# A change to a kernel

A Trainium2 kernel in raw Bass. Each change is traced through the code before it is run; then its result is given, and at the end why.

## The inputs

From the reference program:

~~~python
D_MODEL = 1024
BATCH = 1
SEQ = 1024
DEPTH = 1
D_MIX = 2 * D_MODEL
D_A = D_MIX // 2
D_B = D_MIX - D_A
A_GROUPS = 8
A_GROUP_DIM = D_A // A_GROUPS
A_CHUNK = 128
B_HEADS = 4
B_DK = D_B // 2 // B_HEADS
B_DV = D_B // B_HEADS
B_GATE_RANK = 16
B_GATE_TAU = 16.0
B_CHUNK = 64
D_IN = 3 * D_A + 2 * B_HEADS * B_DK + 2 * D_B + B_GATE_RANK
EPS = 1e-6
_first_inputs = first_inputs
_narrow_inputs = first_inputs
D_PLE = 256
M_HEADS = 4
M_HEAD_DIM = 128
M_WIDTH = M_HEADS * M_HEAD_DIM
M_CONV = 5
M_CHUNK = 64
N_GATE = 4 * M_HEADS
A_HEADS = 8
A_KV_HEADS = 2
A_HEAD_DIM = 64
A_WIDTH = A_HEADS * A_HEAD_DIM
A_KV_WIDTH = A_KV_HEADS * A_HEAD_DIM
A_GROUP = A_HEADS // A_KV_HEADS
WINDOW = 128
A_BLOCK = 128
MIX_WIDTH = M_WIDTH + A_WIDTH
IN_WIDTH = 4 * M_WIDTH + N_GATE + A_WIDTH + 2 * A_KV_WIDTH
D_FF = ((-(-8 * D_MODEL // 3) + 255) // 256) * 256
ALPHA = (2 * DEPTH) ** 0.25
BETA = (8 * DEPTH) ** -0.25
LN_EPS = 1e-5
MH_EPS = 1e-6
_first_inputs_2 = second_inputs
def setup_inputs(seed=0):
    out = dict(first_inputs(seed))
    for name, value in second_inputs(seed + 1).items():
        if name != "x":
            out[name + "_2"] = value
    for name, value in third_inputs(seed + 2).items():
        if name != "x":
            out[name + "_3"] = value
    return out
def setup_inputs(seed=0):
    import zlib
    import numpy as np
    out = dict(_drawn_inputs(seed))
    spreads = {}
    factors = {}
    for name, (base, spread) in spreads.items():
        noise = np.random.default_rng([zlib.crc32(name.encode()), seed]).standard_normal(out[name].shape)
        drawn = base * np.exp(spread * noise) if base else spread * noise
        out[name] = __import__('jax').numpy.asarray(drawn.astype(out[name].dtype))
    for name, factor in factors.items():
        out[name] = (out[name] * factor).astype(out[name].dtype)
    return out
~~~

## The kernel

This version passes the check below. Parts that the changes do not touch are left out, as marked.

~~~python
import math
from contextlib import ExitStack
import concourse.bass as bass
from concourse import mybir
P = 128
S = 1024
HALF = 512
DT = 8
F32 = mybir.dt.float32
F32R = mybir.dt.float32r
ACT = mybir.ActivationFunctionType
ALU = mybir.AluOpType
# ... lines 13 to 20 left out
PLACES = {}
class Phase:
    def __init__(self, nc, name, side="left"):
        self.nc, self.name, self.side, self.stack, self.sems = nc, name, side, ExitStack(), []
# ... lines 25 to 34 left out
    def sb(self, name, shape, dt=F32):
# ... lines 36 to 41 left out
        PLACES[got.name] = self.nc.sbuf_base - size if self.side == "left" else self.nc.sbuf_top
        return got
    def ps(self, name, shape, dt=F32):
        return self.stack.enter_context(self.nc.psum_tensor(f"{self.name}_{name}", shape, dt))
    def sem(self, name):
        self.sems.append(self.stack.enter_context(self.nc.semaphore(f"{self.name}_{name}")))
        return self.sems[-1]
# ... lines 49 to 53 left out
    def __init__(self, ph, name, KT, within=None, over=None):
# ... lines 55 to 62 left out
    def rows(self, k):
        return self.hi[:, k, :], self.lo[:, k, :]
class Ahead:
    def __init__(self, nc, ph, name, landed):
        self.tile, self.landed, self.count = ph.sb(name, [P, S]), landed, [16 * n for n in landed.used]
        self.raw = [self.tile[:, i * HALF:(i + 1) * HALF] for i in range(2)]
# ... lines 69 to 73 left out
    def wait(self, engine, i, count):
        engine.wait_ge(self.landed.sems[i], count[i])
class Landed:
    def __init__(self, ph):
        self.sems, self.used = [ph.sem(f"ahead_landed{i}") for i in range(2)], [0, 0]
def halves_of(w):
    return [w[:, i * HALF:(i + 1) * HALF] for i in range(2)]
# ... lines 81 to 83 left out
    for x, pair, k in blocks:
        nc.scalar.activation(pair.hi[:, k, :], x[:, k, :], ACT.Copy).then_inc(rounded, 1)
def split_low(nc, ve, blocks, rounded, split_done, done=0):
    for n, (x, pair, k) in enumerate(blocks):
# ... lines 88 to 90 left out
    def __init__(self, w, KT, rhs, NB, act=None, dve=None, late=None, pairs=False, pads=0):
        assert NB % 2 == 0 and NB >= 4
        self.w, self.KT, self.rhs, self.NB, self.J = w, KT, rhs, NB, NB // 2
        self.act, self.dve, self.late, self.pairs, self.pads = act, dve, late, pairs, pads
ASIDE_BLOCK = 10.9
def project_chain(nc, name, stages, splits=(), join=None, block_sum=None, lead_of=None, ahead=None, aside=None):
# ... lines 97 to 99 left out
    begin, acts, at, acted = [], [], 0, 0
# ... lines 101 to 107 left out
        raw = [ph.sb(f"raw{i}", [P, KT_MAX * P]) if ahead is None or i else ahead.tile for i in range(2)]
        fetched = list(ahead.count) if ahead is not None else None
        wh = [ph.sb(f"wh{i}", [P, KT_MAX * P], F32R) for i in range(2)]
        wl = [ph.sb(f"wl{i}", [P, KT_MAX * P], F32R) for i in range(2)]
        tmp = [ph.sb(f"tmp{i}", [P, S + 2 * pads]) for i in range(2)] if acted else [None] * 2
        conv = [ph.sb(f"conv{i}", [P, S]) for i in range(2)] if pads else [None] * 2
        space = ph.ps("space", [P, (2 if lead_of is None else 4) * S])
        acc = [space[:, i * S:(i + 1) * S] for i in range(2)]
# ... lines 116 to 123 left out
        rounded = ph.sem("rounded")
# ... lines 125 to 366 left out
                def _(pool):
                    weave(beside.sums(pool, nc.gpsimd))
            if join is not None:
                @block.gpsimd
                def _(pool):
                    pool.wait_ge(acc_ready, at)
                    join_blocks(nc.gpsimd, join, range(5, DT))
def join_blocks(engine, join, blocks):
    pair, x = join
# ... lines 376 to 390 left out
    return Stage(w, DT, rhs, NB, act=copy, dve=convolve, late=silu, pads=PAD)
def copy_stage(nc, w, rhs, NB, dst, func=ACT.Copy):
    return Stage(w, DT, rhs, NB, act=lambda n, acc, tmp: nc.scalar.activation(dst[:, n, :], acc[:], func))
def add_stage(nc, w, KT, rhs, NB, dst):
    return Stage(w, KT, rhs, NB, dve=lambda n, acc, tmp, conv: nc.vector.tensor_tensor(dst[:, n, :], dst[:, n, :], acc[:], ALU.add))
class Aside:
    def __init__(self, scalar=(), vector=None, tensor=None, sync=None):
        self.scalar, self.vector, self.tensor, self.sync = scalar, vector, tensor, sync
# ... lines 399 to 404 left out
        first = min(due, key=lambda i: (due[i], i))
# ... lines 406 to 408 left out
    def __init__(self, ph, name, pair, weights, takes, plan, slots=2, lead=8.0, ahead=None, fetched=False, after=None):
        self.nc, self.pair, self.weights, self.takes, self.plan, self.slots, self.lead = ph.nc, pair, weights, takes, plan, slots, lead
        self.ahead, self.first, self.next = ahead, list(ahead.count) if fetched else None, after
        self.raw = [ph.sb(f"{name}_raw{i}", [P, self.PIECE])[:] for i in range(2)] if ahead is None else ahead.raw
        self.wh = [ph.sb(f"{name}_wh{i}", [P, DT * P], F32R) for i in range(slots)]
        self.wl = [ph.sb(f"{name}_wl{i}", [P, DT * P], F32R) for i in range(slots)]
        self.acc = [ph.ps(f"{name}_acc{i}", [P, HALF]) for i in range(2)]
        self.landed = [ph.sem(f"{name}_landed{i}") for i in range(2)]
# ... lines 417 to 424 left out
        at = start + i * length / 4 - self.lead
# ... lines 426 to 430 left out
        for n, (b, i, cols) in enumerate(self.pieces()):
# ... lines 432 to 443 left out
        for n, (b, i, cols) in enumerate(self.pieces()):
# ... lines 445 to 458 left out
        for n, (b, i, cols) in enumerate(self.pieces()):
# ... lines 460 to 491 left out
    def __init__(self, ph, name, feed, taps_of, bias_of, out_of, before=None, slots=2):
        self.nc, self.feed, self.taps_of, self.bias_of, self.out_of, self.before, self.slots = ph.nc, feed, taps_of, bias_of, out_of, before, slots
        self.rows = [ph.sb(f"{name}_rows{i}", [P, S + 2 * PAD]) for i in range(slots)]
        self.padded = ph.sem(f"{name}_padded")
        self.tapped, self.smoothed = ph.sem(f"{name}_tapped"), ph.sem(f"{name}_smoothed")
        self.order = {}
# ... lines 498 to 511 left out
        for rows in self.rows:
# ... lines 513 to 551 left out
def out_projection(nc, name, w, mixes, x, block_sum, x_pair=None, ahead=None):
# ... lines 553 to 568 left out
    def __init__(self, nc, ph, name, consts, tables, banks, x, out, g, b, eps, centre_at, scale_at, scale_step, sums=None, free=(), sq=None, paired=True, second_at=0.0, rows=None, halves=(0, 1)):
        self.nc, self.consts, self.x, self.out, self.g, self.b, self.eps = nc, consts, x, out, g, b, eps
# ... lines 571 to 573 left out
        self.sums, self.free, self.second_at, self.halves = sums, free, second_at, halves
        self.sq = free[0].sq if free else sq or [ph.sb(f"{name}_sq{i}", [P, HALF]) for i in range(self.SQUARES)]
        self.rows = rows or [ph.sb(f"{name}_rows{h}", [DT // 2, P]) for h in range(2)]
        self.meaned = [ph.sem(f"{name}_meaned{h}") for h in range(2)]
        self.centred, self.squared, self.summed = (ph.sem(f"{name}_{what}") for what in ("centred", "squared", "summed"))
# ... lines 579 to 594 left out
        tile, before = self.sums
# ... lines 596 to 633 left out
        each = 2 if self.paired is not None else 1
# ... lines 635 to 687 left out
    def __init__(self, nc, ph, name, x, pair, at, step, ready, read=None):
        self.nc, self.x, self.pair, self.at, self.step, self.ready, self.read = nc, x, pair, at, step, ready, read
        self.rounded = ph.sem(f"{name}_rounded")
        self.low = [ph.sem(f"{name}_low{i}") for i in range(2)]
# ... lines 692 to 710 left out
    def wait(self, pe, h, k):
        pe.wait_ge(self.low[k % 2], DT // 2 * h + k // 2 + 1)
def norm_tables(nc, ph, consts, inside=None):
# ... lines 714 to 717 left out
    landed = ph.sem("tables_landed")
    def loads(sp):
        yield -41.0
        sp.dma_start(pick[:].rearrange("p a b -> p (a b)"), consts["pick_rows"]).then_inc(landed, 16)
        sp.dma_start(spread[:].rearrange("p a b -> p (a b)"), consts["spread_rows"]).then_inc(landed, 16)
    return (pick, spread, landed), loads
class Lead:
    def __init__(self, nc, ph, consts, bank, inside, x, pair, block_sum, g, b, first=None):
# ... lines 726 to 730 left out
        self.first, self.weights_at, self.wait = first, 12.6, self.split.wait
# ... lines 732 to 738 left out
    def sync(self, sp):
        return [self.table_loads(sp)] + ([self.first.loads(sp)] if self.first is not None else [])
# ... lines 741 to 750 left out
class Embedding:
    KT, AT, EACH = 2, 7.5, 3.7
    def __init__(self, nc, ph, bank, inside, w, source, base, pair):
        self.nc, self.bank, self.w, self.source, self.base, self.pair = nc, bank, w, source, base, pair
        C = self.KT * P
        self.raw = [inside(f"emb_raw{i}", [P, C], 3 * S + i * C) for i in range(2)]
        self.wh = [inside(f"emb_wh{i}", [P, C], 3 * S + (2 + i) * C, F32R) for i in range(2)]
        self.wl = [inside(f"emb_wl{i}", [P, C], 4 * S + i * C, F32R) for i in range(2)]
        self.p_landed, self.w_landed = [ph.sem(f"emb_p_landed{h}") for h in range(2)], [ph.sem(f"emb_w_landed{i}") for i in range(2)]
        self.p_high, self.p_low = ph.sem("emb_p_high"), ph.sem("emb_p_low")
        self.w_high, self.w_low = ph.sem("emb_w_high"), ph.sem("emb_w_low")
        self.ready, self.taken = [ph.sem(f"emb_ready{h}") for h in range(2)], [ph.sem(f"emb_taken{h}") for h in range(2)]
    def end(self):
        return self.AT + self.EACH * DT
# ... lines 765 to 840 left out
    def __init__(self, nc, name, KT, high, low):
        self.hi = nc.alloc_sbuf_tensor_at(f"{name}_hi", [P, KT, S], F32R, offset=high)
        self.lo = nc.alloc_sbuf_tensor_at(f"{name}_lo", [P, KT, S], F32R, offset=low)
# ... lines 844 to 872 left out
    def end(self, s, o):
        return self.at[self.pos[s, o] + 1]
# ... lines 875 to 898 left out
    def derived_at(self, n):
        if n < self.slots:
            return self.begin + self.step * n
        return max(self.plan.at[n - self.slots + 1] + 0.3, self.begin + self.step * n)
# ... lines 903 to 952 left out
class FastInputs:
    def __init__(self, nc, ph, plan, x, weights):
        self.nc, self.plan, self.weights = nc, plan, weights
        KQ = FAST_ROWS
# ... lines 957 to 969 left out
class FastLeadInputs:
# ... lines 971 to 988 left out
    def source(self, o, k):
        if o in ("B11", "B21"):
            return self.x[:, k if o == "B11" else FAST_ROWS + k, 0:HALF]
        return self.inputs.full[o][:, k]
# ... lines 993 to 1012 left out
    def lowering(self, o, ve):
        for k in range(FAST_ROWS):
# ... lines 1015 to 1026 left out
            if bias is None:
                done = self.nc.vector.tensor_tensor(self.inputs.low[o][:, k], self.source(o, k), high, ALU.subtract)
            else:
                done = self.nc.vector.scalar_tensor_tensor(out=self.inputs.low[o][:, k], in0=self.source(o, k), scalar=bias, in1=high,
# ... lines 1031 to 1077 left out
class FastHidden:
# ... lines 1079 to 1094 left out
    def loads(self, sp):
        for g in range(len(self.plan.blocks())):
# ... lines 1097 to 1099 left out
            source = self.hidden[g * P:(g + 1) * P, :].rearrange("p (h s) -> p h s", h=2)
# ... lines 1101 to 1113 left out
class FastProducts:
    BANKS = (0, 1, 6, 7, 4, 5, 2, 3)
    def __init__(self, nc, ph, plan, inputs, weights, hidden, space):
# ... lines 1117 to 1122 left out
    def bank(self, s, o):
        i = self.BANKS[self.plan.pos[s, o] % 8]
        return self.space[:, i * HALF:(i + 1) * HALF]
    def block(self, m):
        return self.space[:, m % 4 * S:(m % 4 + 1) * S]
    def ready(self, engine, s, o):
        engine.wait_ge(self.weights.used, self.plan.pos[s, o] + 1)
    def first(self, pe, lead_waits):
        for n, (s, o) in enumerate(self.plan.order[:self.plan.ups]):
            operand = FAST_INPUT[o]
            w, acc, high, low = n % self.weights.slots, self.bank(s, o), self.inputs.high[operand], self.inputs.low[operand]
            for k in range(FAST_ROWS):
# ... lines 1135 to 1144 left out
                wk = slice(k * P, (k + 1) * P)
# ... lines 1146 to 1149 left out
    def second(self, pe):
        for n in range(self.plan.ups, len(self.plan.order)):
# ... lines 1152 to 1162 left out
            for k in steps:
# ... lines 1164 to 1166 left out
                wk = slice((k - steps.start) * P, (k - steps.start + 1) * P)
# ... lines 1168 to 1173 left out
            last.then_inc(self.weights.used, 1)
    def adding(self, ve, out, first_ready):
# ... lines 1176 to 1192 left out
def fast_lead(nc, ph, inputs, space, consts, x, block_sum, g, scale_at, centre_at=(2.0, 7.0), banks=((0, 1), (4, 5), (6, 7)), step=1.0, halves=(0, 1)):
    def inside(label, shape, at, dt=F32):
        return nc.alloc_sbuf_tensor_at(f"{ph.name}_{label}", shape, dt, offset=PLACES[inputs.hi.name] + DT * 4 * HALF + 4 * at)
    tables, table_loads = norm_tables(nc, ph, consts, inside)
    bank = [space[:, i * HALF:(i + 1) * HALF] for i in range(8)]
    sq = [inside(f"sq{i}", [P, HALF], i * HALF) for i in range(RowNorm.SQUARES)]
    norm = RowNorm(nc, ph, "lead", consts, tables, tuple([bank[i] for i in pair] for pair in banks), x, x, g, None, 1e-5, centre_at, scale_at, step,
                   sums=(block_sum, None), sq=sq, halves=halves, rows=[inside(f"rows{h}", [DT // 2, P], 4 * S + HALF + (h + 1) * P) for h in range(2)])
# ... lines 1201 to 1208 stand in the diff
    def at(self, n):
        return self.begin + self.step * n
    def loads(self, sp, h):
        T = len(self.tiles)
        for n, rows in enumerate(self.sources):
# ... lines 1214 to 1219 stand in the diff
        for n in range(len(self.sources)):
            yield self.at(n) + 0.3 + 2 * self.each * (2 - h)
            sp.wait_ge(self.made, 4 * n + 2 + 2 * (1 - h))
            sp.dma_start(self.out[n][:, 2 * h:2 * h + 2, :], self.tiles[n % T][:, 2 * h:2 * h + 2, :]).then_inc(self.stored[n % T][h], 16)
    def sync(self, sp):
        return [self.loads(sp, 1), self.loads(sp, 0), self.stores(sp, 1), self.stores(sp, 0)]
    def wait(self, engine, count):
        T = len(self.tiles)
        for i in range(T):
            for sem in self.stored[i]:
                if i < count:
                    engine.wait_ge(sem, 16 * len(range(i, count, T)))
    def sums(self, engine, unit):
        T = len(self.tiles)
        for n in range(len(self.sources)):
            q11, q12, q21, q22 = (self.tiles[n % T][:, q, :] for q in range(4))
            yield self.at(n)
            engine.wait_ge(self.landed[n % T][1], 16 * (n // T) + 16)
            unit.tensor_tensor(q22, q21, q22, ALU.add).then_inc(self.made, 1)
            yield self.at(n) + self.each
            engine.wait_ge(self.landed[n % T][0], 16 * (n // T) + 16)
            engine.wait_ge(self.made, 4 * n + 1)
            unit.tensor_tensor(q21, q11, q21, ALU.subtract).then_inc(self.made, 1)
            yield self.at(n) + 2 * self.each
            engine.wait_ge(self.made, 4 * n + 2)
            unit.tensor_tensor(q11, q22, q11, ALU.subtract).then_inc(self.made, 1)
# ... lines 1246 to 1273 stand in the diff
        self.pairs, self.chunks = pairs, chunks
        self.order = [(s, o) for o in FAST_ORDER for s in range(self.OPEN)] + [(s, o) for s in range(self.OPEN, pairs) for o in FAST_ORDER]
        self.ups = len(self.order)
        self.order += [(pairs + FAST_ROWS * c + p, o) for c in range(chunks) for o in FAST_ORDER for p in range(FAST_ROWS)]
        self.pos = {step: n for n, step in enumerate(self.order)}
        self.at, at = [], 0.0
        for n in range(len(self.order)):
            at = max(at, starts.get(n, 0.0))
            self.at.append(at)
            at += self.ROW * FAST_ROWS
        self.at.append(at)
    def rows(self, s):
        return FAST_ROWS
    def chunk(self, s):
        return (s - self.pairs) // FAST_ROWS
    def end(self, s, o):
        return self.at[self.pos[s, o] + 1]
# ... lines 1291 to 1293 left out
class GatedPlan(SevenPlan):
    def __init__(self, pairs, sizes, starts):
# ... lines 1296 to 1307 left out
    def rows(self, s):
        return FAST_ROWS if s < self.pairs else self.sizes[self.chunk(s)] // 2
# ... lines 1310 to 1313 left out
class SevenWeights:
    RAW = 8
    def __init__(self, nc, ph, plan, source, slots, begin, step):
# ... lines 1317 to 1320 left out
        self.landed = [ph.sem(f"raw_landed{i}") for i in range(self.RAW)]
        self.high_done, self.low_done, self.used = (ph.sem(name) for name in ("high_done", "low_done", "used"))
    def derived_at(self, n):
        if n < self.slots:
            return self.begin + self.step * n
        return max(self.plan.at[n - self.slots + 1] + 0.3, self.begin + self.step * n)
    def loads(self, sp):
# ... lines 1328 to 1347 left out
class SevenChunks:
    def __init__(self, nc, ph, plan, inputs, kept, stored):
        self.nc, self.plan, self.inputs, self.kept, self.stored, self.used = nc, plan, inputs, kept, stored, inputs.weights.used
        self.landed = {o: ph.sem(f"chunk_landed_{o}") for o in FAST_PREPARED}
# ... lines 1352 to 1359 left out
    def loads(self, sp):
        for c, operand in self.order():
# ... lines 1362 to 1365 left out
            source = self.kept[operand][FAST_ROWS * c:FAST_ROWS * c + rows].rearrange("k p s -> p k s")
# ... lines 1367 to 1383 left out
    def __init__(self, summed, *args, **named):
        super().__init__(*args, **named)
        self.blocks_summed = summed
# ... lines 1387 to 1399 left out
    def __init__(self, nc, ph, plan, inputs, weights, space, tail=0):
        self.nc, self.plan, self.inputs, self.weights, self.space, self.tail = nc, plan, inputs, weights, space, tail
        self.read_by = {o: ph.sem(f"read_{o}") for o in FAST_ORDER}
    def round(self, n):
        return self.tail if n >= len(self.plan.order) - self.tail else 8
    def bank(self, s, o):
        n = self.plan.pos[s, o]
        i = self.BANKS[(n - self.round(n)) % 8]
        return self.space[:, i * HALF:(i + 1) * HALF]
    def ready(self, engine, s, o):
        engine.wait_ge(self.weights.used, self.plan.pos[s, o] + 1)
# ... lines 1411 to 1434 left out
    def __init__(self, nc, ph, plan, sources, quarter, slots, begin, step):
        super().__init__(nc, ph, plan, sources, slots, begin, step)
        self.quarter = quarter
        self.tile_landed = [ph.sem(f"tile_landed{i}") for i in range(self.TILES)]
# ... lines 1439 to 1441 left out
    def source(self, s, o):
        return super().source(s, o) if s < self.plan.pairs else self.tile(self.plan.pos[s, o])[1]
# ... lines 1444 to 1478 left out
    def __init__(self, nc, ph, tile, each, early):
        self.nc, self.tile, self.each, self.early, self.jobs = nc, tile, each, early, []
        self.landed, self.stored = ([ph.sem(f"side_{what}{h}") for h in range(2)] for what in ("landed", "stored"))
        self.made = ph.sem("side_made")
# ... lines 1483 to 1498 left out
    def sync(self, sp):
        return [self.loads(sp, False), self.loads(sp, True), self.stores(sp, False), self.stores(sp, True)]
    def wait(self, engine, jobs):
        for h in range(2):
            engine.wait_ge(self.stored[h], 16 * jobs)
# ... lines 1504 to 1516 left out
    def __init__(self, nc, ph, consts, tables, banks, x, out, g, source):
        super().__init__(nc, ph, "pre", consts, tables, (None,) + banks, x, out, g, None, 1e-6, (3.3, 13.6), (11.6, 21.4), 0.72, paired=False)
        self.source = source
        self.landed = [[ph.sem(f"x_landed{h}_{i}") for i in range(DT // 2)] for h in range(2)]
# ... lines 1521 to 1591 left out
            def _(pool):
                weave(split.lowering(pool, nc.gpsimd, 1))
# ... lines 1594 to 1908 left out
def linear_attention(nc, d, consts, cols, pair, logits, v, qk, ahead, after):
    with Phase(nc, "gla") as ph:
# ... lines 1911 to 1917 left out
        def gate(m):
# ... lines 1919 to 1928 left out
        with nc.Block() as block:
            @block.sync
            def _(sp):
                weave(feed.loads(sp))
            @block.tensor
            def _(pe):
                weave(feed.products(pe), gla.scores(pe), gla.products(pe), gla.turning_back(pe))
            @block.scalar
            def _(se):
                weave(feed.high(se), feed.taking(se), gla.exponentials(se), gla.turning(se), gla.sizes(se), gla.outputs(se))
            @block.vector
            def _(ve):
                def gating():
                    for m, b in enumerate(gates):
                        for half in range(2):
# ... lines 1944 to 1948 left out
                            nc.vector.tensor_tensor(attended(qk, m)[:, c], attended(qk, m)[:, c], tmp[:], ALU.mult).then_inc(gated, 1)
                weave(feed.low(ve), gla.arguments(ve), gla.deriving(ve), gla.masking(ve), gla.states(ve), gla.scaling(ve), gating())
def spatial_gates(nc, d, consts, cols, pair, qk, out, ahead, after):
    RING, TILE, G, T = 4, 5.6, 8, 4
    with Phase(nc, "sgu") as ph:
        raw = ahead.raw + [ph.sb(f"raw{i}", [P, HALF])[:] for i in range(2, RING)]
        first = list(ahead.count)
        wh, wl = ph.sb("wh", [P, DT, HALF], F32R), ph.sb("wl", [P, DT, HALF], F32R)
# ... lines 1957 to 1963 left out
        w_high, w_low, w_used = ph.sem("w_high"), ph.sem("w_low"), ph.sem("w_used")
        v_ready, gelu_done, measured = ph.sem("v_ready"), ph.sem("gelu_done"), ph.sem("measured")
# ... lines 1966 to 1975 left out
        streaming = done[-1]
# ... lines 1977 to 1980 left out
        def gate(m, func):
            def take(se, half, c, bank):
                if 2 * m + half >= 2:
                    se.wait_ge(gated, 2 * m + half - 1)
                return nc.scalar.activation(tmp[half][:], bank[:], func)
            return take
# ... lines 1987 to 1992 stand in the diff
                def weights():
                    for c in range(2 * DT):
                        if c < 2:
                            continue
                        yield -20.0 + c if c < RING else weight_at(c) - 4.0
                        if c >= RING:
                            sp.wait_ge(w_low, c - RING + 1)
                        half, k = c // DT, c % DT
                        sp.dma_start(raw[c % RING], w3[:, k, half * HALF:(half + 1) * HALF]).then_inc(w_landed[c % RING], 16)
                    for i in range(2):
                        yield weight_at(2 * DT - 1) + 2.0 + i
                        sp.wait_ge(w_low, max(range(i, 2 * DT, RING)) + 1)
                        ahead.fetch(sp, i, after[i])
                def small():
# ... lines 2007 to 2013 stand in the diff
                    for m in range(2 * DT):
                        half, n = m // DT, m % DT
                        for k in range(DT):
# ... lines 2017 to 2019 left out
                            if n == 0:
                                pe.wait_ge(w_low, DT * half + k + 1)
# ... lines 2022 to 2028 left out
                        last.then_inc(v_ready, 1)
                def sums():
# ... lines 2031 to 2053 left out
            def _(se):
                def weights():
                    for c in range(2 * DT):
                        yield weight_at(c)
                        if c < 2:
                            ahead.wait(se, c, first)
# ... lines 2060 to 2145 left out
def first_block(nc, d, consts, const_loads, cols, x, carry):
    gate = x
    with Phase(nc, "b1") as ph:
        h = ph.sb("h", [P, DT, S])
        pair = Pair(ph, "x", DT, within=h)
        ahead = Ahead(nc, ph, "ahead", consts["landed"])
        with Phase(nc, "b1l", side="right") as pl:
            logits = pl.sb("logits", [P, GLA_H, S])
# ... lines 2154 to 2166 stand in the diff
        raw = ahead.raw
        wh, wl = ph.sb("wh", [P, DT, NV], F32R), ph.sb("wl", [P, DT, NV], F32R)
        bank = [ph.ps(f"bank{i}", [P, HALF]) for i in range(8)]
# ... lines 2170 to 2173 left out
        norms, ready, ready_at, step, w_at, extra = norm_of(ph, tables, (mean, scale, total))
        w_landed = [ph.sem(f"w_landed{i}") for i in range(2)]
        wg_landed = ph.sem("wg_landed")
        w_high, w_low = ph.sem("w_high"), ph.sem("w_low")
        gate_read, gate_ready, gates_done = ph.sem("gate_read"), ph.sem("gate_ready"), ph.sem("gates_done")
        v_ready, v_taken = ph.sem("v_ready"), ph.sem("v_taken")
# ... lines 2180 to 2190 left out
        with nc.Block() as block:
            @block.sync
            def _(sp):
                def weights():
                    for k in range(DT):
# ... lines 2196 to 2198 left out
                        if k >= 2:
                            sp.wait_ge(w_low, k - 1)
                        sp.dma_start(raw[k % 2], w_v[:, k, :]).then_inc(w_landed[k % 2], 16)
                    for i in range(2):
                        yield w_at + 2.0 * DT + 3.0 + 2.0 * i
                        sp.wait_ge(w_low, DT - 1 + i)
# ... lines 2205 to 2207 left out
            def _(pool):
                def weights():
                    for k in range(DT):
                        yield w_at + 0.7 + 2.0 * k
                        pool.wait_ge(w_high, k + 1)
                        nc.gpsimd.tensor_tensor(wl[:, k, :], raw[k % 2], wh[:, k, :], ALU.subtract).then_inc(w_low, 1)
# ... lines 2214 to 2272 left out
            def _(ve):
                weave(*(n.centring(ve) for n in norms), *(n.inverses(ve) for n in norms), *(n.scaling(ve) for n in norms),
                      split.lowering(ve, nc.vector, 0), *(e(ve) for e in extra["vector"]), once(rows_at + 0.5, lambda: rows.vector(ve)))
# ... lines 2276 to 2479 left out
            def _(pool):
                for n in range(1, 2 * M_H):
                    halves.weigh(pool, n)
# ... lines 2483 to 2756 left out
            def _(pool):
                nc.gpsimd.memset(v[:, :, :, M_DH:], 1.0)
                pool.wait_ge(conv.smoothed, 1)
                halves.weigh(pool, 0)
# ... lines 2761 to 2953 left out
        def quarter(p, q):
            return {"C11": base[:, 2 * p, left], "C12": base[:, 2 * p, right], "C21": base[:, 2 * p + 1, left], "C22": base[:, 2 * p + 1, right]}[q]
# ... lines 2956 to 3005 left out
            def _(pe):
                weave(norm.means(pe), norm.picking(pe), norm.spreading(pe), first.products(pe), products.tensor(pe, lead_waits))
# ... lines 3008 to 3285 left out
            def _(sp):
                sp.dma_start(pick[:].rearrange("p a b -> p (a b)"), picks).then_inc(pick_landed, 16)
                sp.dma_start(spread[:].rearrange("p a b -> p (a b)"), spreads).then_inc(spread_landed, 16)
# ... lines 3289 to 3408 left out
    def end(self, u):
        return self.at[u] + self.step * (self.KT - 1) + 0.7
    def derived_at(self, u):
        return max(self.at[u] - 4.5, self.end(u - 2) + 0.2) if u >= 2 else self.at[u] - 4.5
# ... lines 3413 to 3994 left out
    def index(self, at):
        return [job[0] for job in self.jobs].index(at)
    def loads(self, sp):
        yield 0.0
        sp.dma_start(self.pick[:].rearrange("p a b c -> p (a b c)"), self.consts["pick_heads"]).then_inc(self.picks_landed, 16)
        sp.dma_start(self.spread[:].rearrange("p a b -> p (a b)"), self.consts["spread_heads"]).then_inc(self.picks_landed, 16)
# ... lines 4001 to 4330 left out
def third_feed_forward(nc, name, d, consts, cols, x, y, block_sum, sink):
    CHUNKS, PAIRS, ahead = FF3_CHUNKS, FF3_PAIRS, consts["sums_ahead"]
    plan = SevenPlan(PAIRS, CHUNKS, {0: 6.0, 8: 28.0})
    kept = {o: nc.dram_tensor(f"{name}_{o}", (PAIRS, P, HALF), F32, kind="Internal").ap() for o in FAST_PREPARED}
    plain = nc.dram_tensor(f"{name}_plain", (P, DT, S), F32, kind="Internal").ap()
    late_sums = nc.dram_tensor(f"{name}_sums", (PAIRS - SUMS_AHEAD, P, 4, HALF), F32, kind="Internal").ap()
# ... lines 4337 to 4398 left out
        def quarter(p, q):
            return {"C11": y[:, 2 * p, left], "C12": y[:, 2 * p, right], "C21": y[:, 2 * p + 1, left], "C22": y[:, 2 * p + 1, right]}[q]
# ... lines 4401 to 4465 left out
            def _(pe):
                weave(norm.means(pe), norm.picking(pe), norm.spreading(pe), products.tensor(pe, lead_waits), last.means(pe), last.picking(pe), last.spreading(pe))
# ... lines 4468 to 4632 left out
def left_first_projection(nc, name, w, mix, pair, x, block_sum, consts, g, ahead):
    KT, ROW, BEGIN = 4, 0.68, 3.0
# ... lines 4635 to 4637 left out
    def end(m):
        return BEGIN + ROW * KT * (m + 1)
# ... lines 4640 to 4658 left out
            def _(sp):
                def loads():
                    for n in range(1, DT):
                        yield -20.0 + n
                        sp.dma_start(raw[n], w[n]).then_inc(landed[n], 16)
                weave(loads(), table_loads(sp))
# ... lines 4665 to 4732 left out
def third_block(nc, d, consts, cols, x, base, block_sum, carry, sink):
    dram = {"g_gc": nc.dram_tensor("g_gc", (GATE_ROWS, S), F32, kind="Internal").ap(),
            "g_beta": nc.dram_tensor("g_beta", (GATE_ROWS, S), F32, kind="Internal").ap(),
            "g_end": nc.dram_tensor("g_end", (GATE_ROWS, DT), F32, kind="Internal").ap(),
            "g_heads": nc.dram_tensor("g_heads", (4 * G_H * P, S), F32, kind="Internal").ap()}
    dram["n_tables"] = nc.dram_tensor("n_tables", (8, GRID, RPB_R * GRID), F32, kind="Internal").ap()
# ... lines 4739 to 4812 left out
def build_program(nc, d, layers=(1, 2, 3)):
    with Phase(nc, "all") as ph:
# ... lines 4815 to 4827 left out
        consts["le3"] = squares[:, SQUARES.index("le"):SQUARES.index("le") + 1, :].broadcast_to([P, 8, P])
        with ExitStack() as carry:
            y = first_block(nc, d, consts, const_loads, cols, x, carry)
            with Phase(nc, "sum") as ps:
                block_sum = ps.sb("block_sum", [P, S])
                base = second_block(nc, d, consts, cols, x, y, block_sum, carry)
                third_block(nc, d, consts, cols, x, base, block_sum, carry, sink=d["outT"])
# ... lines 4835 to 4840 stand in the diff
def column(v):
    return v.reshape(-1, P).T
def causal_squares():
    import numpy as np
# ... lines 4845 to 4849 left out
def first_arrays(a):
    import numpy as np
    w = a["w_in"][0]
    cuts = np.cumsum([1024, 1024, 1024, 512, 512, 1024, 1024])
    au, av, ag, bq, bk, bv, bg, lr = np.split(w, cuts, axis=1)
    out = {"w_au": rows_weight(au), "w_agate": rows_weight(ag), "w_bgate": rows_weight(bg),
           "w_qk": rows_weight(w[:, 3072:4096]), "w_av": tokens_weight(av), "w_bv": tokens_weight(bv),
# ... lines 4857 to 4863 stand in the diff
def arrays_of(a, layers=(1, 2, 3)):
    import numpy as np
    out = {"xT": a["x"][0].T.reshape(DT, P, S).transpose(1, 0, 2).reshape(P, DT * S)}
    eye = np.eye(DT, dtype=np.float32)
    out["pick_rows"], out["spread_rows"] = np.tile(eye.reshape(1, DT * DT), (P, 1)), np.repeat(eye, P, axis=1)
# ... lines 4869 to 4901 left out
~~~

## The check

Each version is built for the chip and then run in the instruction-level simulator with its race detector on. The run must end, and the outputs must be finite and agree with the reference within bounds. A version can fail by a data race, a semaphore race, a deadlock, NaN or inf, wrong values, a read of memory that it has not written, or a refusal by the build. The simulator fills memory that was never written with NaN and refuses most reads of bytes that still belong to an earlier tile. The race detector takes semaphore waits and drains, with what follows from them, as order. Queue order serves between TensorE's matmuls and transposes, except in the row-tile case below; on another engine it does not order a compute instruction's write after an earlier compute instruction's read, whatever the distance. It also counts as data races, when nothing orders them, two engines on one PSUM bank and 32-partition quadrant, reads included; two matmuls from different row tiles of one tiling mode into one bank and quadrant; and two Pool instructions in which different Q7 cores both read or both write the same 16 partitions, the cores being counted from each operand's start partition. A wait on an engine's compute instruction covers its earlier compute instructions. Most reads of SBUF or PSUM bytes last written under another tensor's name are refused, padding included.

## Change 1, to the kernel above

~~~diff
--- before.py
+++ after.py
@@ -1201,8 +1201,8 @@
     return norm, table_loads, bank, inside
 class WeightSums:
     PLACE = {"S2": 0, "S4": 1, "S3": 2, "S1": 3}
-    def __init__(self, nc, ph, name, tiles, sources, out, stored, begin, step, each, before=4.5):
-        self.nc, self.tiles, self.sources, self.out, self.stored = nc, tiles, sources, out, stored
+    def __init__(self, nc, ph, name, tiles, sources, out, stored, begin, step, each, before=4.5, free=None):
+        self.nc, self.tiles, self.sources, self.out, self.stored, self.free = nc, tiles, sources, out, stored, free
         self.begin, self.step, self.each, self.before = begin, step, each, before
         self.landed = [[ph.sem(f"{name}_landed{i}{h}") for h in range(2)] for i in range(len(tiles))]
         self.made = ph.sem(f"{name}_made")
@@ -1214,6 +1214,8 @@
             yield self.at(n) - self.before + 2 * self.each * (1 - h)
             if n >= T:
                 sp.wait_ge(self.stored[n % T][h], 16 * (n // T))
+            elif self.free is not None:
+                self.free(sp)
             sp.dma_start(self.tiles[n % T][:, 2 * h:2 * h + 2, :], rows[h].rearrange("p (q s) -> p q s", q=2)).then_inc(self.landed[n % T][h], 16)
     def stores(self, sp, h):
         T = len(self.tiles)
@@ -1246,28 +1248,39 @@
             yield self.at(n) + 3 * self.each
             engine.wait_ge(self.made, 4 * n + 3)
             unit.tensor_tensor(q12, q12, q11, ALU.subtract).then_inc(self.made, 1)
+def first_rows(d, n):
+    return [d["w_out1"][2 * (n // 2 * 2 + i) + n % 2] for i in range(2)]
 def third_rows(d, s):
     if s < FF3_PAIRS:
         return [d["w1_3"][DT * (s // FAST_ROWS) + FAST_ROWS * i + s % FAST_ROWS] for i in range(2)]
     c, p = (s - FF3_PAIRS) // FAST_ROWS, s % FAST_ROWS
     return [d[f"w2_3_{c}"][2 * p + i] for i in range(2)]
 class SumsAhead:
-    TILES = 2
+    EARLY, TILES = 20, 2
     def __init__(self, nc, ph, d):
         self.nc = nc
         self.pairs = [*range(SUMS_AHEAD), *range(FF3_PAIRS, 2 * FF3_PAIRS)]
-        self.sources = [third_rows(d, s) for s in self.pairs]
-        self.out = nc.dram_tensor("sums_ahead", (len(self.pairs), P, 4, HALF), F32, kind="Internal").ap()
-        self.stored = [[ph.sem(f"sums_stored{i}{h}") for h in range(2)] for i in range(self.TILES)]
-    def work(self, ph):
-        tiles = [ph.sb(f"block{i}", [P, 4, HALF]) for i in range(self.TILES)]
-        return WeightSums(self.nc, ph, "ahead", [t[:] for t in tiles], self.sources, self.out, self.stored, 36.0, 6.8, 1.3)
+        self.sources = [first_rows(d, n) for n in range(DT)] + [third_rows(d, s) for s in self.pairs]
+        self.out = nc.dram_tensor("sums_ahead", (len(self.sources), P, 4, HALF), F32, kind="Internal").ap()
+        self.early_stored = [[ph.sem(f"early_stored{i}{h}") for h in range(2)] for i in range(self.TILES)]
+        self.late_stored = [[ph.sem(f"sums_stored{h}") for h in range(2)]]
+    def early(self, ph, tiles, begin, step, free):
+        return WeightSums(self.nc, ph, "early", tiles, self.sources[:self.EARLY], [self.out[n] for n in range(self.EARLY)], self.early_stored,
+                          begin, step, 1.3, free=free)
+    def late(self, ph, begin, step):
+        tile = ph.sb("block", [P, 4, HALF])
+        return WeightSums(self.nc, ph, "late", [tile[:]], self.sources[self.EARLY:], [self.out[n] for n in range(self.EARLY, len(self.sources))],
+                          self.late_stored, begin, step, 1.3)
     def wait(self, engine):
         for i in range(self.TILES):
-            for sem in self.stored[i]:
-                engine.wait_ge(sem, 16 * len(range(i, len(self.pairs), self.TILES)))
+            for sem in self.early_stored[i]:
+                engine.wait_ge(sem, 16 * len(range(i, self.EARLY, self.TILES)))
+        for sem in self.late_stored[0]:
+            engine.wait_ge(sem, 16 * (len(self.sources) - self.EARLY))
+    def first_sums(self, n, o):
+        return self.out[n][:, WeightSums.PLACE[o], :]
     def sums(self, s, o):
-        return self.out[self.pairs.index(s)][:, WeightSums.PLACE[o], :]
+        return self.out[DT + self.pairs.index(s)][:, WeightSums.PLACE[o], :]
 class SevenPlan:
     ROW, OPEN = 0.68, 4
     def __init__(self, pairs, chunks, starts):
@@ -1987,6 +2000,9 @@
         funcs = {"b": ACT.Silu, "u": ACT.Gelu, "a": ACT.Silu}
         source = {"b": d["w_bgate"], "u": d["w_au"], "a": d["w_agate"]}
         feed = Feed(ph, "feed", pair, [source[kind][n] for kind, n in order], [gate(m, funcs[kind]) for m, (kind, n) in enumerate(order)], plan)
+        blocks = nc.alloc_sbuf_tensor_at("sgu_blocks", [P, SumsAhead.TILES, 4, HALF], F32, offset=PLACES[wh.name])
+        sums_ahead = consts["sums_ahead"].early(ph, [blocks[:, i] for i in range(SumsAhead.TILES)], streaming + 10.0, 9.5,
+                                                lambda sp: sp.wait_ge(v_ready, 2 * DT))
         with nc.Block() as block:
             @block.sync
             def _(sp):
@@ -2007,7 +2023,11 @@
                     yield 1.0
                     sp.dma_start(ws[:].rearrange("p g t -> p (g t)"), d["w_sT"]).then_inc(ws_landed, 16)
                     sp.dma_start(shift[:].rearrange("p g t -> p (g t)"), d["b_s"].broadcast_to([P, G * P])).then_inc(bs_landed, 16)
-                weave(weights(), small(), feed.loads(sp))
+                weave(weights(), small(), feed.loads(sp), *sums_ahead.sync(sp))
+                sums_ahead.wait(sp, SumsAhead.EARLY)
+            @block.gpsimd
+            def _(pool):
+                weave(sums_ahead.sums(pool, nc.gpsimd))
             @block.tensor
             def _(pe):
                 def values():
@@ -2154,13 +2174,186 @@
             first_head(nc, d, consts, const_loads, cols, x, h, pair, logits, ahead, halves_of(d["w_qk"][0]))
             qk = ph.sb("qk", [P, DT, S])
             linear_attention(nc, d, consts, cols, pair, logits, x, qk, ahead, [d["w_av"][:, k * 2 * HALF:k * 2 * HALF + HALF] for k in range(2)])
-        spatial_gates(nc, d, consts, cols, pair, qk, gate, ahead, halves_of(d["w_out1a"][0]))
+        spatial_gates(nc, d, consts, cols, pair, qk, gate, ahead, [d["w_out1"][j][:, HALF:S] for j in range(2)])
         y = carry.enter_context(Phase(nc, "b1y", side="right")).sb("y", [P, DT, S])
-        mixes = [Pair(ph, "mixg", DT, within=gate, over=h), Pair(ph, "mixa", DT, within=qk, over=pair.hi)]
-        project_chain(nc, "b1_out", [copy_stage(nc, d["w_out1a"], mixes[0].rows, 8, y),
-                                     add_stage(nc, d["w_out1b"], DT, lambda k: mixes[1].rows(k // 2 + 4 * (k % 2)), 8, y)],
-                      splits=[(gate, mixes[0], DT), (qk, mixes[1], DT)], ahead=ahead, aside=consts["sums_ahead"])
+        seven_out(nc, d, consts, gate, qk, y, pair.hi, h, ahead)
     return y
+OUT_ORDER = ("A12", "A11", "S4", "S3", "S2", "S1", "A22")
+SUMMED = ("T3", "T1", "T2", "T4")
+class OutPlan:
+    ROW, BEGIN = 0.68, 1.5
+    def __init__(self):
+        self.order = [(p, j, o) for o in OUT_ORDER for p in range(FAST_ROWS) for j in range(2)]
+        self.pos = {item: n for n, item in enumerate(self.order)}
+        self.at = [self.BEGIN + self.ROW * FAST_ROWS * n for n in range(len(self.order) + 1)]
+    def pass_at(self, i):
+        return self.at[2 * FAST_ROWS * i]
+    def end(self, p, o):
+        return self.at[self.pos[p, 1, o] + 1]
+def seven_out(nc, d, consts, first, second, y, high_over, low_over, ahead):
+    RAW, SLOTS = 6, 5
+    left, right = slice(0, HALF), slice(HALF, S)
+    plan, sums_ahead = OutPlan(), consts["sums_ahead"]
+    fetched = list(ahead.count)
+    ITEMS = len(plan.order)
+    def source(p, j, o):
+        if o in FAST_SUMS:
+            return sums_ahead.first_sums(2 * p + j, o)
+        row = d["w_out1"][2 * (2 * p + (o == "A22")) + j]
+        return row[:, left] if o == "A11" else row[:, right]
+    def operand(o, k):
+        q = k // 2 + 4 * (k % 2)
+        return {"B11": first[:, k, left], "T2": first[:, k, left], "B12": first[:, k, right], "T1": first[:, k, right],
+                "B21": second[:, q, left], "T4": second[:, q, left], "B22": second[:, q, right], "T3": second[:, q, right]}[o]
+    with Phase(nc, "b1_out") as ph:
+        raw = ahead.raw + [ph.sb(f"raw{i}", [P, HALF])[:] for i in range(2, RAW)]
+        wh = [ph.sb(f"wh{i}", [P, HALF], F32R) for i in range(SLOTS)]
+        wl = [ph.sb(f"wl{i}", [P, HALF], F32R) for i in range(SLOTS)]
+        late = sums_ahead.late(ph, 22.0, 14.5)
+        hi = nc.alloc_sbuf_tensor_at("b1_out_hi", [P, 2, DT, HALF], F32R, offset=PLACES[high_over.name])
+        lo = nc.alloc_sbuf_tensor_at("b1_out_lo", [P, 2, DT, HALF], F32R, offset=PLACES[low_over.name])
+        space = ph.ps("space", [P, 4 * S])
+        landed = [ph.sem(f"landed{i}") for i in range(RAW)]
+        w_high, w_low, used = ph.sem("w_high"), ph.sem("w_low"), ph.sem("used")
+        rounded, lowered, summed = ph.sem("rounded"), ph.sem("lowered"), ph.sem("summed")
+        copied = {o: ph.sem(f"copied_{o}") for o in ("A12", "A11", "S4", "S3")}
+        added = {o: ph.sem(f"added_{o}") for o in ("A11", "S2", "S1", "A22")}
+        joined12, joined21 = ph.sem("joined12"), ph.sem("joined21")
+        def bank(p, o):
+            i = (FAST_ROWS * OUT_ORDER.index(o) + p) % 8
+            return space[:, i * HALF:(i + 1) * HALF]
+        def quarter(p, i, j):
+            return y[:, 2 * p + i, (left, right)[j]]
+        def ready(engine, p, o):
+            engine.wait_ge(used, plan.pos[p, 1, o] + 1)
+        def round_at(i, k):
+            if i == 0:
+                return 0.6 + 0.66 * k
+            return plan.pass_at(1) - 13.0 + 1.5 * k if i == 1 else plan.pass_at(i - 1) + 1.0 + 1.8 * k
+        def derived_at(n):
+            return max(-0.1 + 2.2 * n, plan.at[max(n - SLOTS + 1, 0)] + 0.3)
+        with nc.Block() as block:
+            @block.sync
+            def _(sp):
+                def weights():
+                    for n, (p, j, o) in enumerate(plan.order):
+                        if n < 2:
+                            continue
+                        if n >= RAW:
+                            yield derived_at(n - RAW) + 1.5
+                            sp.wait_ge(w_low, n - RAW + 1)
+                        else:
+                            yield -20.0 + n
+                        sp.dma_start(raw[n % RAW], source(p, j, o)).then_inc(landed[n % RAW], 16)
+                weave(weights(), *late.sync(sp))
+                late.wait(sp, len(late.sources))
+            @block.tensor
+            def _(pe):
+                for n, (p, j, o) in enumerate(plan.order):
+                    i, w, acc = OUT_ORDER.index(o), n % SLOTS, bank(p, o)
+                    pe.wait_ge(w_low, n + 1)
+                    if j == 0 and i >= 2:
+                        earlier = OUT_ORDER[i - 2]
+                        if earlier in copied:
+                            pe.wait_ge(copied[earlier], p + 1)
+                        if earlier in added:
+                            pe.wait_ge(added[earlier], p + 1)
+                    for kk in range(FAST_ROWS):
+                        k, wk = FAST_ROWS * j + kk, slice(kk * P, (kk + 1) * P)
+                        if p == 0:
+                            pe.wait_ge(lowered, DT * i + k + 1)
+                        nc.tensor.matmul(acc, wh[w][:, wk], hi[:, i % 2, k], start=(k == 0), stop=False)
+                        nc.tensor.matmul(acc, wh[w][:, wk], lo[:, i % 2, k], start=False, stop=False)
+                        last = nc.tensor.matmul(acc, wl[w][:, wk], hi[:, i % 2, k], start=False, stop=(k == DT - 1))
+                    last.then_inc(used, 1)
+            @block.scalar
+            def _(se):
+                def weights():
+                    for n in range(ITEMS):
+                        yield derived_at(n)
+                        if n < 2:
+                            ahead.wait(se, n, fetched)
+                        else:
+                            se.wait_ge(landed[n % RAW], 16 * (n // RAW) + (0 if n % RAW < 2 else 16))
+                        if n >= SLOTS:
+                            se.wait_ge(used, n - SLOTS + 1)
+                        nc.scalar.activation(wh[n % SLOTS][:], raw[n % RAW], ACT.Copy).then_inc(w_high, 1)
+                def operands():
+                    for i, o in enumerate(OUT_ORDER):
+                        name = FAST_INPUT[o]
+                        for k in range(DT):
+                            yield round_at(i, k)
+                            if i >= 2 and k == 0:
+                                se.wait_ge(used, 2 * FAST_ROWS * (i - 1))
+                            if name in SUMMED:
+                                se.wait_ge(summed, DT * SUMMED.index(name) + k + 1)
+                            nc.scalar.activation(hi[:, i % 2, k], operand(name, k), ACT.Copy).then_inc(rounded, 1)
+                def copies(o, i, j):
+                    for p in range(FAST_ROWS):
+                        yield plan.end(p, o) + 0.1
+                        ready(se, p, o)
+                        nc.scalar.activation(quarter(p, i, j), bank(p, o), ACT.Copy).then_inc(copied[o], 1)
+                weave(weights(), operands(), copies("A12", 0, 0), copies("A11", 1, 1), copies("S4", 0, 1), copies("S3", 1, 0))
+            @block.vector
+            def _(ve):
+                def weights():
+                    for n in range(ITEMS):
+                        yield derived_at(n) + 0.65
+                        ve.wait_ge(w_high, n + 1)
+                        nc.vector.tensor_tensor(wl[n % SLOTS][:], raw[n % RAW], wh[n % SLOTS][:], ALU.subtract).then_inc(w_low, 1)
+                def operands():
+                    for i, o in enumerate(OUT_ORDER):
+                        name = FAST_INPUT[o]
+                        for k in range(DT):
+                            yield round_at(i, k) + 0.7
+                            ve.wait_ge(rounded, DT * i + k + 1)
+                            nc.vector.tensor_tensor(lo[:, i % 2, k], operand(name, k), hi[:, i % 2, k], ALU.subtract).then_inc(lowered, 1)
+                def adding(o):
+                    for p in range(FAST_ROWS):
+                        yield plan.end(p, o) + 0.1
+                        acc, c11, c12, c21, c22 = bank(p, o), quarter(p, 0, 0), quarter(p, 0, 1), quarter(p, 1, 0), quarter(p, 1, 1)
+                        ready(ve, p, o)
+                        if o == "A11":
+                            ve.wait_ge(copied["A12"], p + 1)
+                            ve.wait_ge(copied["A11"], p + 1)
+                            nc.vector.tensor_tensor(c11, c11, acc, ALU.add).then_inc(added[o], 1)
+                        elif o == "S2":
+                            ve.wait_ge(copied["A11"], p + 1)
+                            nc.vector.tensor_tensor(c22, c22, acc, ALU.add).then_inc(added[o], 1)
+                        elif o == "S1":
+                            ve.wait_ge(joined12, p + 1)
+                            ve.wait_ge(joined21, p + 1)
+                            nc.vector.tensor_tensor(c12, c12, acc, ALU.add)
+                            nc.vector.tensor_tensor(c22, c21, acc, ALU.add).then_inc(added[o], 1)
+                        else:
+                            ve.wait_ge(added["S1"], p + 1)
+                            nc.vector.tensor_tensor(c21, c21, acc, ALU.add).then_inc(added[o], 1)
+                weave(weights(), operands(), *(adding(o) for o in added))
+            @block.gpsimd
+            def _(pool):
+                def differences(name, at, out, a, less, ready_for):
+                    for k in range(DT):
+                        yield at + 1.5 * k
+                        ready_for(k)
+                        nc.gpsimd.tensor_tensor(operand(out, k), operand(a, k), operand(less, k),
+                                                ALU.add if name == "T2" else ALU.subtract).then_inc(summed, 1)
+                def third(k):
+                    pool.wait_ge(lowered, 2 * DT + k + 1)
+                def before(count):
+                    return lambda k: pool.wait_ge(summed, count * DT + k + 1)
+                def joining():
+                    for p in range(FAST_ROWS):
+                        yield plan.end(p, "S2") + 1.0
+                        pool.wait_ge(added["S2"], p + 1)
+                        pool.wait_ge(copied["S4"], p + 1)
+                        nc.gpsimd.tensor_tensor(quarter(p, 0, 1), quarter(p, 0, 1), quarter(p, 1, 1), ALU.add).then_inc(joined12, 1)
+                        yield plan.end(p, "S2") + 2.4
+                        pool.wait_ge(copied["S3"], p + 1)
+                        nc.gpsimd.tensor_tensor(quarter(p, 1, 0), quarter(p, 1, 0), quarter(p, 1, 1), ALU.add).then_inc(joined21, 1)
+                at = plan.pass_at(1) + 4.5
+                weave(differences("T3", at, "T3", "B22", "B12", third), differences("T1", at + 12.5, "T1", "B12", "B11", before(0)),
+                      differences("T2", at + 25.0, "T2", "T3", "B11", before(1)), differences("T4", at + 37.5, "T4", "B21", "T2", before(2)),
+                      joining(), late.sums(pool, nc.gpsimd))
 def head_stage(nc, name, consts, x, y, pair, norm_of, w_gates, ga, gb, w_v, v_take, rows_of, ahead, after, rows_late=15.0):
     R, NV = GATE_ROWS, HALF
     with Phase(nc, name) as ph:
@@ -4835,6 +5028,9 @@
 def rows_weight(w):
     K, N = w.shape
     return w.reshape(K // P, P, N // P, P).transpose(2, 1, 0, 3).reshape(N // P, P, K)
+def paired_weight(first, second):
+    import numpy as np
+    return np.stack([np.concatenate([w[:, :, j * HALF:(j + 1) * HALF] for w in (first, second)], axis=2) for j in range(2)], axis=1).reshape(2 * DT, P, S)
 def tokens_weight(w):
     K, N = w.shape
     return w.reshape(K // P, P, N).transpose(1, 0, 2).reshape(P, (K // P) * N)
@@ -4857,7 +5053,7 @@
            "w_lr": lr.reshape(DT, P, 16).transpose(1, 0, 2).reshape(1, P, DT * 16),
            "w_a2": a["w_a2"][0].reshape(16, 4, P).transpose(1, 0, 2),
            "w_sT": a["a_w_s"][0].transpose(2, 0, 1).reshape(P, 8 * P),
-           "b_s": a["a_b_s"].reshape(1, 8 * P), "w_out1a": rows_weight(a["w_out"][0][0:1024]), "w_out1b": rows_weight(a["w_out"][0][1024:])}
+           "b_s": a["a_b_s"].reshape(1, 8 * P), "w_out1": paired_weight(rows_weight(a["w_out"][0][0:1024]), rows_weight(a["w_out"][0][1024:]))}
     columns = {"pre_g": column(a["pre_norm_g"]), "post_g": column(a["post_norm_g"]), "b_a2": column(a["b_a2"]),
                "b_norm_g": column(a["b_norm_g"]), "a_ln_g": column(a["a_ln_g"]), "a_ln_b": column(a["a_ln_b"])}
     return out, columns, {}
~~~

### Trace

1. Hunks in order.
- `WeightSums`: optional `free` wait before the first loads into each tile.
- `SumsAhead`: 8 `first_rows` sources put first; `early` (20 sources, 2 tiles, `early_stored`), `late` (one tile `block`, `late_stored`); `sums` index shifted by `DT`.
- `spatial_gates`: `blocks` aliased at `wh`'s place; early sums on SP and a new Pool stream.
- `first_block`: fetch of `w_out1[j][:, HALF:S]`; `seven_out` replaces `project_chain` with its `aside`.
- `seven_out`: `raw` 6, `wh`/`wl` 5, `hi`/`lo` aliases, 8 PSUM banks, new semaphores.
- Host: `paired_weight`, `w_out1`.

2. `blocks` is 2×4×512×4 = 16 KiB, exactly `wh` ([P, 8, 512] F32R). Does a load overwrite `wh` under a reader? `free` is `sp.wait_ge(v_ready, 2 * DT)`, and `values` increments `v_ready` once per m, 16 times. The last matmul follows `w_low` ≥ 16, so the subtractions reading `wh` are covered too. Each tile half is DMA-written under the new name before `landed` releases Pool. A cycle on SP would need a load for `values` queued behind this wait; it sits at `streaming + 10 - 4.5`, and the definition of `done`, whose last entry `streaming` is, is left out. `sums_ahead.wait(sp, 20)` waits 160 on each semaphore, ten stores each, which matches.

3. Sums in `WeightSums`, n = 0: q22 = A21+A22 (place 3, S1), q21 = A11−A21 (place 2, S3), q11 = S1−S3 read as `q22 − q11` = S1−A11 (place 0, S2), q12 = A12−S2 (place 1, S4). These are the Winograd forms. With one tile, the reload of half h waits `stored[0][h]` ≥ 16n. The store of half 1 waits `made` 4n+2, but op 3 still reads q22. Times: load h=1 for n+1 at at(n)+10, after its store. Is op 3's read of q22 ordered before that reload? Store time is at(n)+0.3+2·1.3·1 = +2.9 with wait 4n+2+0 for h=1. The reload overwrites q22, and op 3 increments `made` to 4n+3. On SP the store of h=0 at +5.5 waits `made` ≥ 4n+4 and is queued before the load at +10 (late) or at(n+2)−4.5 (early). That wait closes it.

4. Host layout. `w_out1[2b+j]` = [first[b] k-blocks 4j..4j+3 | second[b] same]. `source`: A11 and A12 use row 2(2p)+j, A22 uses 2(2p+1)+j. `first_rows(n=2p+j)` gives 2(2p+i)+j for i = 0, 1. The prefetch `w_out1[j][:, HALF:S]` equals items n = 0, 1 (p=0, A12). `second` index q = k//2+4(k%2) repeats the removed `mixes[1].rows` mapping. Consistent.

5. Algebra, assuming `FAST_INPUT` (left out) pairs A12·B21, A11·B11, S4·B22, S3·T3, S2·T2, S1·T1, A22·T4. c11 = P2+P1. c22 = P1+P6 = U2. c12 = P3+U2+P5. c21 = P7+U2 = U3, c22 = U3+P5, c21 += A22·T4. T3 = B22−B12, T1 = B12−B11, T2 = T3+B11 = B22−T1, T4 = B21−T2, the negated form that fits the final add. Values close.

6. In-place operands. T3 overwrites B22 after `lowered` ≥ 17+k (pass 2 split of block k). T1 overwrites B12 after T3's `summed`. T2 overwrites B11, ordered through T1 and T3 to `lowered` 17+k, which covers pass 1. T4 overwrites B21 likewise. No summed operand is overwritten afterwards. Pool order: T3 starts at pass_at(1)+4.5 = 27.76 and ends 38.26, T1 40.26–50.76, T2 52.76–63.26, T4 65.26–75.76, so `summed` counts match `SUMMED`.

7. Weight ring. `landed` for slot 0: n=6 waits 16, one DMA so far; slot 2: n=2 waits 16, n=8 waits 32; n=55 (slot 1) waits 144, loads n=7..55 are nine. Reload waits `w_low` n−5. `wh` reuse waits `used` n−4; `wl` inherits it through `w_high`. `hi`/`lo` reuse waits `used` 8(i−1), the end of pass i−2. Rounding of pass 1 spans 10.26–20.76, after pass 0 (to 5.2); pass 2 spans 24.26–36.86, pass 3 starts 46.02. Counts stay in order.

8. Cycles. ACT rounds pass 3 at 46.02+1.8k needing T3 (Pool ≤38.3); pass 4 (T2, 67.8+) needs Pool 52.8+; pass 5 T1; pass 6 T4 at 111. T3's `lowered` 17+k comes at 24.96+1.8k on DVE, after roundings whose own wait is `used` 8. Weights for n=8 derive at max(17.5, at[4]+0.3), earlier. `late.sums` depends on SP loads, which sit behind `w_low` waits of earlier time. The S1 add waits on Pool's joins at end(p,S2)+2.4, well earlier. No cycle shows.

9. PSUM banks: pass i uses banks 4(i%2)+p. Pass A11: ACT copies `bank(p,"A11")` and DVE reads it; DVE waits `copied["A11"]` p+1, so they are serial. Reuse by pass i waits `copied`/`added` of pass i−2: S4 after A12 copied; S3 after both A11; S2 after S4; S1 after S3; A22 after S2 added. Each group starts with `start=(k == 0)`, one group per bank. Closed.

10. Accesses to `y` quarters, p = 0.
- c11: ACT copy, DVE add after `copied["A12"]`.
- c22: ACT copy, S2 add after `copied["A11"]`; Pool reads it after `added["S2"]`; the S1 write `c22 = c21 + acc` waits `joined12` and `joined21`.
- c12: Pool after `copied["S4"]`, DVE after `joined12`.
- c21: Pool after `copied["S3"]`; DVE reads at S1; the A22 write waits `added["S1"]`.
- Neighbours at S1: `c12 += acc` and `c22 = c21 + acc` share only reads of `acc`. The increment on the second covers the first.
All ordered.

11. Pool neighbours. `joining` ops both read c22 with full 128 partitions from partition 0, so each core takes its own 16. The second join inherits `added["S2"]` from the first wait on the same engine. `summed`: ACT waits are met by Pool increments in order.

12. Removed block. `aside` carried the old sums and their final wait; `late.wait(sp, len(late.sources))` replaces it, and `SumsAhead.wait` counts both sets. `first_sums` reads in `seven_out` follow the early phase's SP wait and the block end. `late.sources` needs len > 20; `SUMS_AHEAD` and `FF3_PAIRS` are left out. Any `work` caller was on the `aside` path.

13. Names and operands. `hi` and `lo` are 32 KiB each, over `pair.hi` and `h`, written before being read. `PLACES[pair.hi.name]` depends on `Pair.__init__`, left out; the removed line passed `over=pair.hi` the same way, but the printed lines do not decide it. Pool touches SBUF only; DVE takes one PSUM input. Space: raw 8 + wh/wl 20 + block 8 = 36 KiB, against the chain's raw1 4, wh/wl 16 and two 8 KiB blocks, equal in size.

14. Weighing. No fault follows from the printed lines. The riskiest access is the DMA into `blocks` over `wh`, closed by `sp.wait_ge(v_ready, 2 * DT)`, followed by the single-tile reload of step 3, closed by the `made` 4n+4 wait. The forecast is a pass, with residual risk in queue order and accuracy.

Verdict before the run: it passes the check (chance of passing: 77 in 100).

### Result

The version passed the check. It also gave the right result on a Trainium2 chip.

## Why change 1 passed

A near version failed with a data race:

~~~text
PsumBankConflict: PSUM bank conflict (core 0): DVE READ(b1_out_space) and the earlier Activation READ(b1_out_space) both use PSUM bank 4, partitions 0-31, and nothing orders them: the earlier instruction is Activation instruction #420 and engine DVE is only synchronized with Activation instructions through #418.
Prior Instruction I-6709 : ACT Activation wait:S[b1_out_used]>=10 out=[dt.float32@b1y_y_set+1536:[[8192, 128], [1, 512]]] in=[dt.float32@b1_out_space_set+2048:[[4096, 128], [1, 512]], 0, 1, 0] func=ActivationFunctionType.Copy  update:S[b1_out_copied_A11]++1
[cut]
~~~

From that version to this one:

~~~diff
--- before.py
+++ after.py
@@ -2316,4 +2316,5 @@
                         if o == "A11":
                             ve.wait_ge(copied["A12"], p + 1)
+                            ve.wait_ge(copied["A11"], p + 1)
                             nc.vector.tensor_tensor(c11, c11, acc, ALU.add).then_inc(added[o], 1)
                         elif o == "S2":
~~~

The tightest place is pass `A11` of `seven_out`, the one pass whose bank two engines read: ScalarE in `copies("A11", 1, 1)` and VectorE in `c11 = c11 + acc`. Both are released by the same `used` count (`plan.pos[p, 1, o] + 1`) at the same planned time, so `ready` does not order them against each other. The check counts two engines on one bank and quadrant as a race, reads included. The Trainium skill, "PSUM — Partial Sum Buffer", agrees: such a pair raises a collision error on trn2, and colliding readers mostly get wrong data. The line `ve.wait_ge(copied["A11"], p + 1)` serialises them.

The near version lacks that line. Its message names bank 4, which is (4·1+0) % 8 for p = 0. The prior instruction waits `b1_out_used` >= 10, which is pos (0, 1, A11) = 9 plus one, and increments `b1_out_copied_A11`. The DVE instruction is cut off; it is likely the `A11` add. The remaining wait on `copied["A12"]` covers only an earlier ScalarE copy from bank 0. The near version on a chip: not run.

Other aliasing holds by code: `sp.wait_ge(v_ready, 2 * DT)` guards `blocks` over `wh`. This version was also right on the chip.

The trace in hindsight. Step 9 decided it: "DVE waits `copied["A11"]` p+1, so they are serial".

The times of step 8 hold: at k = 0 `round_at` gives 46.02 for pass 3, 67.78 for pass 4 and 111.3 for pass 6. Step 3 is false in "q11 = S1−S3": the printed `tensor_tensor(q11, q22, q11, ALU.subtract)` gives S1−A11, the value the step then uses. Step 12 is false in "`late.sources` needs len > 20": that bound belongs to `self.sources` of `SumsAhead`, and `late.sources` is only the part after the first 20.

Steps 2 (`streaming`), 5 (`FAST_INPUT`), 12 (`SUMS_AHEAD`) and 13 (`PLACES`, space) rested on left-out lines or guesses; the pass settles the build, queue order and accuracy. Step 14 ranked `blocks` riskiest, not the shared bank.

To carry over. When one PSUM product feeds two outputs through ScalarE and VectorE, check that one reader waits on the other's semaphore; a common wait on the matmul's count does not order the two reads.
